# A change to a kernel

A Trainium2 kernel in raw Bass. Each change is traced through the code before it is run; then its result is given, and at the end why.

## The inputs

From the reference program:

~~~python
D_MODEL = 1024
BATCH = 1
SEQ = 1024
DEPTH = 1
DEC_BATCH = 8
DEC_SEQ = 1
PAST_LEN = 1024
PAGE_SIZE = 128
MIX_WIDTH = D_MODEL
FOX_HEADS = 8
FOX_HEAD_DIM = 64
FOX_WIDTH = FOX_HEADS * FOX_HEAD_DIM
GDN_HEADS = 4
GDN_HEAD_DIM = 128
GDN_WIDTH = GDN_HEADS * GDN_HEAD_DIM
GDN_CONV = 4
GDN_CHUNK = 64
FFN_DIM = 2816
FFN_CONV = 3
Q_BLOCK = 128
EPS = 1e-6
NEG_BIG = -1e30
FORGET_BIAS_INIT = 2.0
IN_SECTIONS = (FOX_WIDTH, FOX_WIDTH, FOX_WIDTH, FOX_HEADS,
               GDN_WIDTH, GDN_WIDTH, GDN_WIDTH, GDN_HEADS, GDN_HEADS, GDN_WIDTH)
IN_WIDTH = sum(IN_SECTIONS)
SPLIT_POINTS = tuple(sum(IN_SECTIONS[:i + 1]) for i in range(len(IN_SECTIONS) - 1))
GDN_QKV_SPLIT = (GDN_WIDTH, 2 * GDN_WIDTH)
kernel_name = 'fox_gdn_parallel_heads_convffn_step'
~~~

The reference program's inputs, by name, type and shape:

~~~text
x_prompt: float32 [1, 1024, 1024]
x_sample: float32 [8, 1, 1024]
cache_k: float32 [1, 80, 128, 8, 64]
cache_v: float32 [1, 80, 128, 8, 64]
cache_logf: float32 [1, 80, 128, 8]
state_gdn: float32 [1, 8, 4, 128, 128]
state_gdn_conv: float32 [1, 8, 3, 1536]
state_ffn_conv: float32 [1, 8, 2, 2816]
page_table: int32 [8, 8]
norm_mix: float32 [1, 1024]
w_in: float32 [1, 1024, 3600]
b_forget: float32 [1, 8]
gdn_a_log: float32 [1, 4]
gdn_dt_bias: float32 [1, 4]
w_gdn_conv: float32 [1, 4, 1536]
gdn_out_norm: float32 [1, 128]
w_out: float32 [1, 1024, 1024]
norm_ffn: float32 [1, 1024]
w_up: float32 [1, 1024, 5632]
w_ffn_conv: float32 [1, 3, 2816]
b_ffn_conv: float32 [1, 2816]
w_down: float32 [1, 2816, 1024]
norm_final: float32 [1024]
~~~

## The kernel

This version passes the check below. Parts that the changes do not touch are left out, as marked.

~~~python
from contextlib import ExitStack
import concourse.bass as bass
from concourse import mybir
ALU = mybir.AluOpType
ACT = mybir.ActivationFunctionType
AX = mybir.AxisListType
F32 = mybir.dt.float32
F32R = mybir.dt.float32r
I32 = mybir.dt.int32
RMAX = bass.bass_isa.ReduceOp.max
ds = bass.ds
P = 128
# ... lines 13 to 17 left out
TOK = SEQ + DEC
GRP = TOK // 3
NG = TOK // GRP
FH, FD = 8, 64
FW = FH * FD
GH, GD = 4, 128
GW = GH * GD
PAGES = 8
TAPS = 4
EXT = (TAPS - 1) + SEQ + TAPS * DEC
CONV = EXT - (TAPS - 1)
# ... lines 29 to 34 left out
NEG_BIG = -1e30
# ... lines 36 to 38 left out
STEPS = 4
# ... lines 40 to 45 left out
class OnChip:
    def __init__(self, sem, mixer_sem, sb, ps, x_dram, mix_dram, gate_dram, gdn_dram, a_dram, t_dram, ident, ones,
                 head_ones, head_rows, row_of, later, causal, level_mask, block_mask, norms, gconv, fconv, out_norm, logf_n,
                 beta_n, gcum_n, page_ids, dec_bias, dec_gates):
        self.sem = sem
# ... lines 51 to 56 left out
        self.gdn_dram = gdn_dram
# ... lines 58 to 83 left out
PAIR = 2
# ... lines 85 to 89 left out
class FirstPair:
    def __init__(self, ahead, sem):
# ... lines 92 to 95 left out
        self.qkv = [take(3 * CONV).rearrange("p (y n) -> p y n", y=3) for _ in range(PAIR)]
        self.gc_row = [take(SEQ) for _ in range(PAIR)]
        self.beta_row = [take(SEQ) for _ in range(PAIR)]
        self.z_silu = [take(TOK) for _ in range(PAIR)]
        self.s_dec = [take(SEQ) for _ in range(PAIR)]
        self.rows_loaded, self.k_loaded, self.v_loaded, self.q_loaded, self.s_loaded, self.z_loaded = (
            [sem(f"g_{n}_loaded{h}") for h in range(PAIR)] for n in ("rows", "k", "v", "q", "s", "z"))
# ... lines 103 to 105 left out
def program(nc, t):
# ... lines 107 to 110 left out
    def mixer_sem(name):
        mixer_sems.append(nc.alloc_semaphore(name))
# ... lines 113 to 119 left out
    with stack:
# ... lines 121 to 124 left out
        gdn_dram = nc.dram_tensor("gdn_scratch", [GH, 4, P, CONV], F32, kind="Internal").ap()
# ... lines 126 to 146 left out
        v = OnChip(sem, mixer_sem, sb, ps, x_dram, mix_dram, gate_dram, gdn_dram, a_dram, t_dram, ident, ones, head_ones, head_rows, row_of,
# ... lines 148 to 151 left out
        first = FirstPair(ahead, sem)
        past_loaded = [mixer_sem("past_loaded_sync"), mixer_sem("past_loaded_gpsimd")]
        with ExitStack() as act_scope:
# ... lines 155 to 159 left out
            with ExitStack() as scope:
                tiles = Tiles(t, v, scope)
# ... lines 162 to 179 left out
def norm_and_gates(nc, t, v, past_loaded, tiles, gate_w):
    with ExitStack() as scope:
# ... lines 182 to 230 left out
        def _(sp):
            sp.dma_start(wg_raw[:, :, 0:FH], w_view[:, :, C_FF:C_FF + FH]).then_inc(wg_loaded, 16)
            sp.dma_start(wg_raw[:, :, FH:], w_view[:, :, C_GA:C_GA + 2 * GH]).then_inc(wg_loaded, 16)
# ... lines 234 to 247 left out
            sp.dma_start(bias[R_A:R_A + GH, :], t["gdn_dt_bias"].rearrange("a h -> h a")).then_inc(b_loaded, 16)
            sp.dma_start(coef[R_A:R_A + GH, :], t["gdn_a_log"].rearrange("a h -> h a")).then_inc(b_loaded, 16)
# ... lines 250 to 394 left out
        def _(dve):
            def copy_out(n):
                dve.wait_ge(x_turned, n + 1)
                width = P if n < NBLK else DEC
                for half in range(2):
                    src = ps[:, 2 * (n % 2) + half].rearrange("p (k t) -> p k t", k=4)[:, :, 0:width]
# ... lines 401 to 436 left out
            dve.tensor_copy(v.gconv[:].rearrange("p k n -> p (k n)"), ps[:, 5, 0:28 * 3 * GH])
# ... lines 438 to 441 left out
            for g in range(NG):
                ins = dve.tensor_scalar(y[:, g * GRP:(g + 1) * GRP], ps[0:GROWS, GATE_BANK[g], 0:GRP], bias[:], sign[:], ALU.add, ALU.mult)
# ... lines 444 to 458 left out
            for r, n in ((R_F, FH), (R_A, GH), (R_B, GH)):
# ... lines 460 to 464 left out
                else:
                    at = 64 if r == R_A else 96
                    out = dsel[r:r + n, at:at + 32].rearrange("p (h b) -> p h b", h=GH)
                    a = g_row.unsqueeze(1).broadcast_to([n, GH, DEC])
                    b = v.ident[r:r + n, r:r + n].unsqueeze(2).broadcast_to([n, GH, DEC])
# ... lines 470 to 484 left out
            for half in range(2):
                rows_n = ps[:, 3 + half, 0:4 * GROWS].rearrange("p (c r) -> p c r", c=4)
                dve.tensor_copy(v.logf_n[:, 4 * half:4 * half + 4, :], rows_n[:, :, R_F:R_F + FH])
                dve.tensor_copy(v.beta_n[:, 4 * half:4 * half + 4, :], rows_n[:, :, R_B:R_B + GH])
            dve.tensor_copy(v.gcum_n[:], ps[:, 5, 0:256].rearrange("p (c r) -> p c r", c=NBLK)[:, :, 0:GH])
            dve.tensor_copy(v.logf_n[0:DEC, NBLK, :], ps[0:DEC, 5, 256 + R_F:256 + R_F + FH]).then_inc(gates_out, 1)
        @block.scalar
        def _(act):
# ... lines 493 to 509 left out
            def upper(r, first=0, end=KC):
                cols = RANGES[r][1]
                for k in range(first, end):
                    act.wait_ge(normed, KC * r + k + 1)
                    act.activation(v.hi[:, k, cols], tmp[:, k % TSLOTS, 0:cols.stop - cols.start], ACT.Copy).then_inc(high, 1)
# ... lines 515 to 521 left out
            for a, n, c in GATE_COLS:
                ins = act.activation(wg_hi[:, :, c:c + n], wg_raw[:, :, a:a + n], ACT.Copy)
            ins.then_inc(wg_split, 1)
            for n in range(NBLK + 1):
# ... lines 526 to 529 left out
                if n == 5:
                    tiles.load(act, 0)
# ... lines 532 to 536 left out
            tiles.split(act, 0)
            factor(2)
            save(1)
            tiles.load(act, 1)
            upper(1)
            tiles.evacuate_fox(act, 0, 0)
            tiles.split(act, 1)
# ... lines 544 to 553 left out
            tiles.evacuate_fox(act, 0, 1)
            act.wait_ge(gate_ready, 1)
            act.activation(gate[R_B:R_B + 32, :], gate[R_B:R_B + 32, :], ACT.Exp).then_inc(beta_ready, 1)
            tiles.evacuate_fox(act, 0, 2)
            for q in range(3, 6):
                tiles.evacuate_fox(act, q // NG, q % NG)
            act.wait_ge(dec_copied, 1)
            act.activation(v.dec_gates[:, 0], v.dec_gates[:, 0], ACT.Exp).then_inc(eg_done, 1)
            for q in range(6, EARLY_PIECES):
                tiles.evacuate_fox(act, q // NG, q % NG, refill=q < EARLY_PIECES - 1)
            act.wait_ge(x_saved, 48)
class Count:
    def __init__(self, sem, per=0):
        self.sem, self.per = sem, per
def need(eng, c, j, n):
    value = j * c.per + n
    if value > 0:
        eng.wait_ge(c.sem, value)
FOX_COL = {"v": C_FV, "k": C_FK, "q": C_FQ}
# ... lines 573 to 598 stand in the diff
    for n in range(3):
        for g in range(NG):
            at["w", n, g] = r
            r += 1
    for j in range(STEPS):
        for slot in range(-1, NBLK):
            for part, pos in enumerate("abc"):
                for n, g in pieces.get((j, slot, pos), ()):
                    at["w", n, g] = r
                    r += 1
                if slot in L2_SLOT:
                    at["l2", j, L2_SLOT.index(slot), part] = r
                    r += 1
            if slot == TAIL_SLOT:
# ... lines 613 to 615 left out
PIECES = piece_places()
RING_AT = ring_counts(PIECES)
def ring_bank(r):
    return r % 2 if r < EARLY_PIECES else 5 + r % 2
class Tiles:
    def __init__(self, t, v, scope):
# ... lines 622 to 625 left out
        self.qT, self.kT, self.vT = (v.sb(n, [P, TOK], F32, scope) for n in ("qT", "kT", "vT"))
# ... lines 627 to 630 left out
        self.piece_done = v.mixer_sem("m_piece_done")
        self.piece_out = v.mixer_sem("m_piece_out")
    def load(self, act, n):
        kind, j = kind_of(n)
        col = (FOX_COL.get(kind) or GDN_COL.get(kind) or 0) + j * P
# ... lines 636 to 638 left out
    def split(self, act, n):
# ... lines 640 to 642 left out
        act.activation(self.w_hi[:, n % 2], self.w_raw[:], ACT.Copy).then_inc(self.w_split_hi, 1)
    def split_lo(self, pool, n):
        pool.wait_ge(self.w_split_hi, n + 1)
        pool.tensor_tensor(self.w_lo[:, n % 2], self.w_raw[:], self.w_hi[:, n % 2].bitcast(F32), ALU.subtract).then_inc(self.w_split_lo, 1)
    def project(self, pe, n, g):
# ... lines 648 to 650 left out
        if r >= 2:
            pe.wait_ge(self.piece_out, r - 1)
        for k in range(KC):
            mm = split_piece(pe, v.ps[:, ring_bank(r), 0:GRP], self.w_hi[:, n % 2, k], self.w_lo[:, n % 2, k],
                             v.hi[:, k, g * GRP:(g + 1) * GRP], v.lo[:, k, g * GRP:(g + 1) * GRP],
                             k, k == 0, k == KC - 1)
        mm.then_inc(self.piece_done, 1)
    def refill(self, act, n, g):
        if n + 2 >= NTILES:
# ... lines 660 to 664 left out
    def evacuate_fox(self, act, n, g, refill=True):
        r = RING_AT["w", n, g]
        dst = {"v": self.vT, "k": self.kT, "q": self.qT}[kind_of(n)[0]]
        act.wait_ge(self.piece_done, r + 1)
        act.activation(dst[:, g * GRP:(g + 1) * GRP], self.v.ps[:, ring_bank(r), 0:GRP], ACT.Copy).then_inc(self.piece_out, 1)
# ... lines 670 to 681 left out
PAST = STEPS * DEC
LAST_WEIGHED = 2
def fox(nc, t, v, tiles, front, first):
    with ExitStack() as scope:
# ... lines 686 to 688 left out
        qT, kT, vT = tiles.qT, tiles.kT, tiles.vT
        def blocks(ap):
            return ap.rearrange("p (c i) -> p c i", i=P)
        ext = sb("gdn_ext", [P, 2, EXT])
# ... lines 693 to 697 left out
        ck_row = sb("ck_row", [P, 2, SEQ])
        diag = front[:, SEQ:SEQ + 4 * P].rearrange("p (a h n) -> p a h n", a=2, h=2)
        prob = sb("prob", [P, 2, 2, SEQ])
        probT = sb("probT", [P, 2, NBLK, P])
        v_past = sb("v_past", [P, 2, PAGES, P])
        v_sum = sb("v_sum", [P, DEC, P])
# ... lines 704 to 709 stand in the diff
        rdiag = blocks(sqr[0:2 * NBLK, 0:SEQ])
        small = sb("fox_small", [P, 812])
        off = [0]
        def sm(n):
            off[0] += n
            assert off[0] <= 812
# ... lines 716 to 727 left out
        def count(name, per):
            return Count(v.mixer_sem("m_" + name), per)
        piece_done, piece_out = tiles.piece_done, tiles.piece_out
        nat_turned, nat_out, nat_stored = count("nat_turned", 1), count("nat_out", 2), count("nat_stored", 64)
        dec_cols, self_done, kv_out = count("dec_cols", 1), count("self_done", 1), count("kv_out", 1)
        q_wide_done, q_wide_out = count("q_wide_done", 1), count("q_wide_out", 2)
        ck_loaded, diag_ready = count("ck_loaded", 16), count("diag_ready", NBLK)
        qk_done, scored = count("qk_done", 2 * NROUND), count("scored", 2 * NROUND)
        expd, p_turned = count("expd", 2 * NBLK), count("p_turned", 2 * NBLK)
        p_out_a, p_out_b = count("p_out_a", COPIES), count("p_out_b", COPIES)
        pv_done, pv_out = count("pv_done", NBLK), count("pv_out", NBLK)
        rinv_ready, r_turned, rdiag_ready = count("rinv_ready", 1), count("r_turned", 1), count("rdiag_ready", 1)
        r_wide, normed, mix_stored = count("r_wide", 1), count("normed", 1), count("mix_stored", 16)
        k_loaded = [count(f"kpast_loaded{i}", 0) for i in range(2)]
        v_loaded = [count(f"vpast_loaded{i}", 0) for i in range(2)]
# ... lines 743 to 752 stand in the diff
        def settle(eng, name):
            eng.sem_inc(passed[name], 1)
        NP_ = t["cache_k"].shape[1]
        def evacuated(eng, kind, j):
            eng.wait_ge(piece_out, RING_AT["w", tile_of(kind, j), NG - 1] + 1)
        block = scope.enter_context(nc.Block())
        @block.sync
        def _(sp):
# ... lines 761 to 766 left out
            def load_past(n, dst, cache, pages, loaded):
                j = n // DEC
                for g, page in enumerate(pages):
# ... lines 770 to 781 left out
                need(sp, normed, j, 1)
                settle(sp, "sp")
                sp.dma_start(v.mix_dram[j][:, 0:SEQ], mix_out).then_inc(mix_stored.sem, 16)
            def store_dec(j):
                need(sp, dec_out, j, 1)
                settle(sp, "sp")
# ... lines 788 to 803 stand in the diff
            for n in range(PAST + DEC):
                j, b = divmod(n, DEC)
                if n < PAST:
                    need(sp, k_used, 0, n - 1)
                    held[n] = pages_of(n)
                    load_k(n, held[n])
                if b == 0 and 0 < j < STEPS:
                    load_ck(j)
                if b == 2 and 0 < j < STEPS:
                    store_mix(j - 1)
                if b == 6 and 0 < j < STEPS:
# ... lines 815 to 820 left out
            sp.wait_ge(mix_stored.sem, 16 * STEPS)
            sp.wait_ge(dec_stored.sem, 16 * STEPS)
        @block.tensor
        def _(pe):
            def project(j, slot, pos):
                for n, g in PIECES.get((j, slot, pos), ()):
                    tiles.project(pe, n, g)
            def l2_sums(j, slot, part):
                if slot not in L2_SLOT:
                    return
                y = L2_SLOT.index(slot)
                r, w = RING_AT["l2", j, y, part], CONV // NG
                need(pe, sq_ready, j, y + 1)
                pe.wait_ge(piece_out, r - 1)
                pe.matmul(ps[:, ring_bank(r), 0:w], v.ones[:], sqr[:, part * w:(part + 1) * w], start=True, stop=True).then_inc(piece_done, 1)
            def turn_tail(j):
                r = RING_AT["tail", j]
                need(pe, conv_done, j, 3)
                pe.wait_ge(piece_out, r - 1)
                for y in range(3):
                    mm = pe.transpose(ps[0:TAPS - 1 + DEC, ring_bank(r), y * P:(y + 1) * P], tail[:, y], v.ident[:])
# ... lines 842 to 884 left out
            def turn_v(j):
                evacuated(pe, "v", j)
                need(pe, scored, j, 0)
                for c in range(NBLK):
                    pe.transpose(ps[:, c // 4, (c % 4) * P:(c % 4 + 1) * P], vT[:, c * P:(c + 1) * P], v.ident[:])
            def turn_k(j):
# ... lines 891 to 893 left out
                mm.then_inc(nat_turned.sem, 1)
            def prologue(j):
                if j < STEPS:
# ... lines 897 to 899 left out
                if j < STEPS:
# ... lines 901 to 905 left out
                if j < STEPS:
# ... lines 907 to 913 left out
                    need(pe, dec_cols, j, 1)
# ... lines 915 to 917 left out
                    pe.transpose(ps[0:DEC, 7, P:2 * P], vT[:, SEQ:TOK], v.ident[:])
# ... lines 919 to 922 left out
                if j:
                    need(pe, rdiag_ready, j - 1, 1)
                    if j < STEPS:
                        need(pe, kv_out, j, 1)
                    need(pe, pv_out, j - 1, NBLK)
                    for half, bank in enumerate((7, 4)):
                        mm = pe.matmul(ps[:, bank, 0:512], v.head_rows[:], rdiag[:, 4 * half:4 * half + 4].rearrange("u c q -> u (c q)"), start=True, stop=True)
                    mm.then_inc(r_wide.sem, 1)
            def slot(j, i):
# ... lines 932 to 949 left out
            for j in range(STEPS + 1):
                prologue(j)
                for i in range(NBLK):
                    if j < STEPS:
                        slot(j, i)
# ... lines 955 to 957 left out
        def _(act):
            def evacuate_gdn(n, g):
                kind, j = kind_of(n)
                r = RING_AT["w", n, g]
                y = GDN_KINDS.index(kind)
                act.wait_ge(piece_done, r + 1)
                if g == 0:
# ... lines 965 to 977 stand in the diff
                    if n_ < GRP:
                        new = e[:, TAPS - 1 + SEQ:].rearrange("p (b i) -> p b i", b=DEC)[:, :, TAPS - 1]
                        ins = act.activation(new, src[:, n_:GRP], ACT.Copy)
                    ins.then_inc(piece_out, 1)
                tiles.refill(act, n, g)
            def pieces_out(j, slot, pos):
                for n, g in PIECES.get((j, slot, pos), ()):
                    if kind_of(n)[0] in FOX_COL:
                        if g == 0:
                            need(act, nat_turned, j, 1)
                            need(act, dec_cols, j, 1)
                            need(act, self_done, j, 1)
                        tiles.evacuate_fox(act, n, g)
                    else:
                        evacuate_gdn(n, g)
            def rstd_out(j, slot, part):
                if slot not in L2_SLOT:
                    return
                y = L2_SLOT.index(slot)
                r, w = RING_AT["l2", j, y, part], CONV // NG
                act.wait_ge(piece_done, r + 1)
                act.activation(sqr[:, part * w:(part + 1) * w], ps[:, ring_bank(r), 0:w], ACT.Copy).then_inc(piece_out, 1)
# ... lines 1000 to 1004 left out
            def store_tail(j):
# ... lines 1006 to 1008 left out
                act.activation(tail_rows[:].rearrange("p y n -> p (y n)"), ps[0:TAPS - 1 + DEC, ring_bank(r), 0:3 * P], ACT.Copy).then_inc(piece_out, 1)
                tp = t["new_gdn_conv_prompt"][0, 0].rearrange("i (y n) -> i y n", y=3)
                ts = t["new_gdn_conv_sample"][0, :, TAPS - 2, :].rearrange("b (y n) -> b y n", y=3)
                act.wait_ge(piece_out, r + 1)
# ... lines 1013 to 1021 left out
            def probs_out(j, i, h):
                n = min(4, i + 1)
                need(act, p_turned, j, 2 * i + h + 1)
                act.activation(probT[:, h, 0:n], ps[:, 2, 0:n * P].rearrange("p (c i) -> p c i", c=n), ACT.Copy).then_inc(p_out_a.sem, 1)
            def values_out(j, i):
# ... lines 1027 to 1029 left out
                act.activation(mix[:, i * P:(i + 1) * P], ps[:, 4, 0:P], ACT.Copy).then_inc(pv_out.sem, 1)
            def tap0(j, y):
                need(act, ctx_in, j, y + 1)
                if y == 0:
                    need(act, nat_stored, j, 64)
                    need(act, y_stored[0], j, 0)
                if y == 1:
                    need(act, y_stored[1], j, 0)
                if y == 2:
                    need(act, y_stored[2], j, 0)
                    need(act, mix_stored, j, 0)
                act.activation(conv[:, y], ext[:, y % 2, 0:CONV], ACT.Copy, scale=conv_j[:, y, 0:1]).then_inc(tap_done.sem, 1)
# ... lines 1042 to 1045 left out
                act.activation(sqr[:], conv[:, y], ACT.Square).then_inc(sq_ready.sem, 1)
            def store_mix(j):
                need(act, normed, j, 1)
                act.dma_start(v.mix_dram[j][:, 0:SEQ], mix_out).then_inc(mix_stored.sem, 16)
            def store_dec(j):
                need(act, dec_out, j, 1)
# ... lines 1052 to 1057 stand in the diff
                act.activation(score[:, b], score[:, b], ACT.Exp).then_inc(dexp.sem, 1)
            def exp_factors(j):
                need(act, fsub_ready, j, 1)
                act.activation(factors, factors, ACT.Exp).then_inc(factors_ready.sem, 1)
            def prologue(j):
                if j:
                    values_out(j - 1, NBLK - 1)
                if j < STEPS:
                    need(act, nat_turned, j, 1)
                    act.activation(v_nat[:, 0:4], ps[:, 0].rearrange("p (c i) -> p c i", c=4), ACT.Copy)
                    need(act, y_stored[0], j, 0)
                    act.activation(k_nat[:, 0:4], ps[:, 2].rearrange("p (c i) -> p c i", c=4), ACT.Copy).then_inc(nat_out.sem, 1)
                    pieces_out(j, -1, "a")
                    need(act, q_wide_done, j, 1)
                    act.activation(q_wide[:, 0:4], ps[:, 2].rearrange("p (c i) -> p c i", c=4), ACT.Copy).then_inc(q_wide_out.sem, 1)
# ... lines 1073 to 1083 left out
                if j:
                    need(act, l2_out, j - 1, 2)
                    store(j - 1, 1, conv[:, 1])
            def slot(j, i):
# ... lines 1088 to 1105 left out
                if i == 3:
                    tap0(j, 2)
                    for y in range(2):
                        need(act, conv_done, j, y + 1)
                        act.activation(conv[:, y], conv[:, y], ACT.Silu)
                    act.drain()
                    square(j, 0)
                rstd_out(j, i, 2)
                if i == TAIL_SLOT:
                    store_tail(j)
# ... lines 1116 to 1133 stand in the diff
                        exp_decode(NBLK * j + i)
                    if j == STEPS and i == 1:
                        store_mix(j - 1)
                    if j and i == 1:
                        exp_factors(j - 1)
            store_dec(STEPS - 1)
            for c in (*y_stored, nat_stored, tail_stored):
                need(act, c, STEPS, 0)
        @block.gpsimd
        def _(pool):
            for s in range(2):
                ins = pool.memset(ext[:, s, 0:TAPS - 1], 0.0)
            ins.then_inc(ext_zeroed, 1)
            tiles.split_lo(pool, 4)
            def make_diag(j, i):
# ... lines 1149 to 1151 left out
                if before >= 0:
                    bj, bi = divmod(before, NBLK)
# ... lines 1154 to 1157 left out
                need(pool, dexp, 0, n + 1)
                need(pool, v_loaded[n % 2], 0, 128 * (n // 2 + 1))
                vb = v_past[:, n % 2].rearrange("p g (h d) -> p (g h) d", h=2)
                probs = score[:, n % DEC].rearrange("p g h -> p (g h)")
                pool.tensor_tensor(vb, vb, probs.unsqueeze(2).broadcast_to([P, 2 * PAGES, FD]), ALU.mult).then_inc(v_weighed.sem, 1)
            def all_max(j):
# ... lines 1164 to 1170 stand in the diff
                    make_diag(j, 1)
                for i in range(NBLK):
                    n = NBLK * j + i
                    if j and i == 0:
# ... lines 1175 to 1182 stand in the diff
        def _(dve):
            def score_round(j, i, p):
                r = ROUND_AT[i, p]
                rest = 512 if p < rounds_of(i) - 1 else i * P
                a = 512 * p
                for h in range(2):
# ... lines 1189 to 1192 left out
                    first = -NEG_BIG if p == 0 else part0[:, u:u + 1]
# ... lines 1194 to 1196 left out
                    if rest > a:
                        part = (part0, part1)[p][:, u:u + 1]
                        ins = dve.tensor_tensor_reduce(out=prob[:, i % 2, h, a:rest], in0=ps[:, h, 0:rest - a], in1=ck_row[:, h, a:rest],
                                                       scale=-SCALE, scalar=first, op0=ALU.add, op1=ALU.min, accum_out=part)
                        first = part
                    if p == rounds_of(i) - 1:
# ... lines 1203 to 1207 left out
                        ins = dve.tensor_tensor_reduce(out=prob[:, i % 2, h, i * P:(i + 1) * P], in0=ps[:, h, i * P - a:(i + 1) * P - a],
                                                       in1=diag[:, i % 2, h], scale=-SCALE, scalar=first, op0=ALU.add, op1=ALU.min,
# ... lines 1210 to 1279 left out
            def context(j, y):
                e = ext[:, y % 2]
                decode = e[:, TAPS - 1 + SEQ:].rearrange("p (b i) -> p b i", b=DEC)
                evacuated(dve, GDN_KINDS[y], j)
                dve.tensor_copy(decode[:, :, 0:3], conv_j[:, y, 4:28].rearrange("p (b i) -> p b i", b=DEC)).then_inc(ctx_in.sem, 1)
                if y == 0 and j:
                    dve.wait_ge(piece_out, RING_AT["tail", j - 1] + 1)
                dve.tensor_copy(tail[:, y, 0:3], e[:, SEQ:SEQ + 3])
                dve.tensor_copy(tail[:, y, 3:3 + DEC], decode[:, :, TAPS - 1])
            def taps(j, y):
                need(dve, tap_done, j, y + 1)
                for i in range(1, TAPS):
                    if i > 1:
                        dve.drain()
                    ins = dve.scalar_tensor_tensor(out=conv[:, y], in0=ext[:, y % 2, i:i + CONV], scalar=conv_j[:, y, i:i + 1], in1=conv[:, y],
                                                   op0=ALU.mult, op1=ALU.add)
                ins.then_inc(conv_done.sem, 1)
# ... lines 1297 to 1299 left out
            def prologue(j):
# ... lines 1301 to 1303 left out
                if j < STEPS:
                    if j:
                        need(dve, conv_done, j, 0)
# ... lines 1307 to 1311 left out
                    dve.tensor_copy(v_dec[:, j % 2], vT[:, SEQ:TOK])
                    dve.tensor_tensor(qk_self, qT[:, SEQ:TOK], kT[:, SEQ:TOK], ALU.mult).then_inc(dec_cols.sem, 1)
                    need(dve, nat_turned, j, 1)
                    dve.tensor_copy(v_nat[:, 4:8], ps[:, 1].rearrange("p (c i) -> p c i", c=4))
                    need(dve, y_stored[0], j, 0)
# ... lines 1317 to 1376 left out
def gdn(nc, t, v, first, space):
    with ExitStack() as scope:
# ... lines 1379 to 1387 left out
        qkv = first.qkv + [sb(f"g_qkv{h}", [P, 3, CONV])[:] for h in second_pair]
        z_silu = first.z_silu + [sb(f"g_z{h}", [P, TOK])[:] for h in second_pair]
# ... lines 1390 to 1430 left out
        def count(name, per):
            return [Count(v.mixer_sem(f"g_{name}{s}"), per) for s in range(PAIR)]
# ... lines 1433 to 1435 left out
        q_loaded, s_loaded, z_loaded = loads("q_loaded", first.q_loaded), loads("s_loaded", first.s_loaded), loads("z_loaded", first.z_loaded)
# ... lines 1437 to 1442 left out
        a_stored, a_loaded = Count(v.mixer_sem("g_a_stored"), 16 * PAIR), Count(v.mixer_sem("g_a_loaded"), 16 * NB)
        solved, t_stored, t_loaded = Count(v.mixer_sem("g_solved"), 1), Count(v.mixer_sem("g_t_stored"), 16), Count(v.mixer_sem("g_t_loaded"), 16 * NB)
        z_done, z_out, xy_done, xy_out = count("z_done", 6), count("z_out", 6), count("xy_done", 6), count("xy_out", 6)
# ... lines 1446 to 1476 left out
        def _(sp):
            def load_first(s, h):
                sp.dma_start(gc_row[h], v.gate_dram[R_A + h:R_A + h + 1, :].broadcast_to([P, SEQ])).then_inc(rows_loaded[h].sem, 16)
                sp.dma_start(beta_row[h], v.gate_dram[R_B + h:R_B + h + 1, :].broadcast_to([P, SEQ])).then_inc(rows_loaded[h].sem, 16)
                sp.dma_start(qkv[h][:, 1], v.gdn_dram[h, 1]).then_inc(k_loaded[h].sem, 16)
            def load_rest(s, h):
                sp.dma_start(qkv[h][:, 2], v.gdn_dram[h, 2]).then_inc(v_loaded[h].sem, 16)
                sp.dma_start(qkv[h][:, 0], v.gdn_dram[h, 0]).then_inc(q_loaded[h].sem, 16)
                sp.dma_start(blocks(s_dec[h]), t["state_gdn"][0, :, h:h + 1].rearrange("b a k e -> k (b a) e")).then_inc(s_loaded[h].sem, 16)
                sp.dma_start(z_silu[h], v.gdn_dram[h, 3][:, 0:TOK]).then_inc(z_loaded[h].sem, 16)
# ... lines 1487 to 1518 left out
            for pair in range(PAIRS):
# ... lines 1520 to 1525 left out
                if pair == 0:
                    for s, h in heads(0):
                        need(sp, o_ready[s], 0, 1)
                        sp.dma_start(v.mix_dram[GH + h], oT[s]).then_inc(mix_stored[s].sem, 16)
# ... lines 1530 to 1533 left out
        def _(pe):
# ... lines 1535 to 1542 left out
            def turn_v(pair, s, h, bank):
                need(pe, v_loaded[h], 0, 16)
                turn(bank, blocks(qkv[h][:, 2, 0:SEQ])).then_inc(v_turned[s].sem, 1)
            def turn_k(pair, s, h, bank):
                need(pe, k_loaded[h], 0, 16)
                turn(bank, blocks(qkv[h][:, 1, 0:SEQ])).then_inc(k_turned[s].sem, 1)
            def keys_keys(pair, s, h, bank):
                need(pe, k_scaled_ready[s], pair, 1)
                per_chunk(bank, blocks(qkv[h][:, 1, 0:SEQ]), blocks(k_scaled[h])).then_inc(kk_done[s].sem, 1)
            def keys_queries(pair, s, h, bank):
                need(pe, q_loaded[h], 0, 16)
                per_chunk(bank, blocks(qkv[h][:, 1, 0:SEQ]), blocks(qkv[h][:, 0, 0:SEQ])).then_inc(qk_done[s].sem, 1)
            def products_32(pair):
                for s, h in heads(pair):
                    need(pe, t_out[s], pair, 2)
                    for c in range(NBLK):
                        for p in range(2):
# ... lines 1560 to 1562 left out
                            if c == NBLK - 1:
                                mm.then_inc(z_done[s].sem, 1)
# ... lines 1565 to 1575 left out
            def products_64(pair):
                even, odd = level_blocks(6, 0)
                for s, h in heads(pair):
                    need(pe, xy_out[s], pair, 4)
                    for hf in range(2):
# ... lines 1581 to 1583 left out
                        mm.then_inc(z_done[s].sem, 1)
# ... lines 1585 to 1591 left out
            def products_16(pair):
                for s, h in heads(pair):
                    need(pe, level_ready[s], pair, 1)
                    need(pe, x0_ready[s], pair, 1)
                    for hf in range(2):
                        for c in range(4 * hf, 4 * hf + 4):
                            mm = pe.matmul(ps[:, 4 * s + hf, (c % 4) * P:(c % 4 + 1) * P], masked_a[pair][s][:, c], inv[s][:, c], start=True, stop=True)
                        mm.then_inc(z_done[s].sem, 1)
# ... lines 1600 to 1718 left out
        def _(act):
# ... lines 1720 to 1755 left out
            def product_out_32(pair, s, p):
# ... lines 1757 to 1759 left out
                act.activation(z_mat[pair][s][odd, :, even], ps[odd, 4 * s + p, 0:256].rearrange("p (c i) -> p c i", c=NBLK), ACT.Copy).then_inc(z_out[s].sem, 1)
            def product_out_64(pair, s, hf):
# ... lines 1762 to 1764 left out
                act.activation(z_mat[pair][s][odd, 4 * hf:4 * hf + 4, even], ps[odd, 4 * s + hf, 0:256].rearrange("p (c i) -> p c i", c=4), ACT.Copy).then_inc(z_out[s].sem, 1)
# ... lines 1766 to 1772 left out
            for pair in range(PAIRS):
# ... lines 1774 to 1792 left out
                for c in range(NBLK):
                    for s, h in heads(pair):
                        need(act, vn_done[s], pair, c + 1)
                        need(act, oc_done[s], pair, c)
                        act.activation(v_new[s][:], ps[:, 3 * s, 0:GD], ACT.Copy).then_inc(vn_out[s].sem, 1)
                    for s, h in heads(pair):
                        need(act, oc_done[s], pair, c + 1)
                        act.activation(oT[s][:, c * P:(c + 1) * P], ps[:, 3 * s + 2, 0:P], ACT.Copy).then_inc(oc_out[s].sem, 1)
# ... lines 1801 to 1806 left out
                if pair == PAIRS - 1:
                    for i in range(2):
                        act.wait_ge(space.wo_loaded[i], 16)
                        act.activation(space.w_hi[:, i], space.w_raw[:, i], ACT.Copy).then_inc(space.wo_hi, 1)
# ... lines 1811 to 1816 left out
        def _(pool):
# ... lines 1818 to 1831 left out
            for s, h in heads(1):
                need(pool, k_loaded[h], 0, 16)
                need(pool, rows_loaded[h], 0, 32)
                pool.tensor_tensor(k_scaled[h], qkv[h][:, 1, 0:SEQ], beta_row[h], ALU.mult).then_inc(k_scaled_ready[s].sem, 1)
# ... lines 1836 to 1848 left out
        def _(dve):
# ... lines 1850 to 1887 left out
            def decay_queries(pair, s, h):
                need(dve, eg_row_ready[s], pair, 1)
                need(dve, qk_done[s], pair, 1)
                dve.tensor_tensor(qkv[h][:, 0, 0:SEQ], qkv[h][:, 0, 0:SEQ], eg_row[h], ALU.mult).then_inc(q_ready[s].sem, 1)
# ... lines 1892 to 1955 left out
            for s, h in heads(0):
                need(dve, k_loaded[h], 0, 16)
                dve.tensor_tensor(k_scaled[h], qkv[h][:, 1, 0:SEQ], beta_row[h], ALU.mult).then_inc(k_scaled_ready[s].sem, 1)
# ... lines 1959 to 2048 left out
def feed_forward(nc, t, v, space):
    with ExitStack() as scope:
# ... lines 2051 to 2074 left out
        conv_done, silu_done, gate_zeroed = v.sem("gate_conv_done"), v.sem("gate_silu_done"), v.sem("gate_zeroed")
        tail_ready, tail_turned, tail_out, tail_stored = v.sem("gt_ready"), v.sem("gt_turned"), v.sem("gt_out"), v.sem("gt_stored")
        ctx_copied = v.sem("gate_ctx_copied")
        KEPT, SLOTS, PASSES, COLS = 4, 4, KC // 2, 2
        UNITS, ROT = FT // 2, FT // 2 - 2
        PIECES = COLS * NG
# ... lines 2081 to 2087 left out
        y_sums, y_rstd_ready, y_turned, y_stored = v.sem("y_sums"), v.sem("y_rstd"), v.sem("y_turned"), v.sem("y_stored")
# ... lines 2089 to 2108 left out
        def _(sp):
# ... lines 2110 to 2151 left out
            for n in range(NBLK + 1):
                sp.wait_ge(y_out[n % 2], n // 2 + 1)
                if n < NBLK:
                    sp.dma_start(t["y_prompt"][0, n * P:(n + 1) * P], act_t[:, 8 + n, 0:D]).then_inc(y_stored, 16)
                else:
                    sp.dma_start(t["y_sample"].rearrange("b a d -> (b a) d"), act_t[0:DEC, 8 + n, 0:D]).then_inc(y_stored, 16)
            sp.wait_ge(ctx_copied, 16)
            sp.wait_ge(y_stored, 16 * (NBLK + 1))
# ... lines 2160 to 2185 left out
        def _(pe):
# ... lines 2187 to 2218 left out
            for g in range(NG):
                if g == 2:
                    pe.wait_ge(sums_out, 1)
                pe.matmul(ps[:, 6 + g % 2, 0:GRP], v.ones[:], total[:, group(g)], start=True, stop=True).then_inc(sums_done, 1)
# ... lines 2223 to 2240 left out
            def down_piece(c, u, j, k):
                n, m, g = UNITS * c + u, j // NG, j % NG
                kk, slot = 2 * u + k, act_slot(c, 2 * u + k)
# ... lines 2244 to 2302 left out
            pe.wait_ge(down_totalled, PIECES * PASSES)
# ... lines 2304 to 2312 left out
        def _(act):
            act.sem_inc(tail_stored, 32)
            def split_out(n):
# ... lines 2316 to 2318 left out
                act.activation(w_hi[:, n % 2], w_raw[:, n % 2], ACT.Copy).then_inc(wo_hi, 1)
            def split_up(f, i):
# ... lines 2321 to 2325 left out
                act.activation(w_hi[:, i], w_raw[:, i], ACT.Copy).then_inc(wu_hi, 1)
            for k in ORDER:
                if k < 6:
                    act.wait_ge(mix_loaded[k], 16)
                act.activation(mix_hi[:, k], mix_tile(k), ACT.Copy).then_inc(mix_hi_ready, 1)
            act.wait_ge(mix_lo_ready, KC)
            for n in range(KC):
                for g in range(NG):
                    act.wait_ge(x_added, NG * n + g + 1)
                    act.activation(v.hi[:, n, group(g)], xT[:, n, group(g)], ACT.Copy, scale=v.norms[:, n, 1:2]).then_inc(x_hi, 1)
# ... lines 2336 to 2343 left out
            for g in range(NG):
                act.wait_ge(sums_done, g + 1)
                act.activation(rstd[:, group(g)], ps[:, 6 + g % 2, 0:GRP], ACT.Ln, scale=1.0 / D, bias=EPS).then_inc(sums_out, 1)
            act.drain()
            act.activation(rstd, rstd, ACT.Exp, scale=-0.5).then_inc(rstd_ready, 1)
            def channel_tile(f):
                act.wait_ge(conv_done, f + 1)
                act.activation(y, y, ACT.Silu).then_inc(silu_done, 1)
# ... lines 2352 to 2358 left out
            def high_down(n):
                act.wait_ge(wd_loaded[n % SLOTS], 16 * (n // SLOTS) + 16)
                if n >= SLOTS:
                    c, u = (n - SLOTS) // UNITS, (n - SLOTS) % UNITS
                    act.wait_ge(down_done if u == UNITS - 1 else wd_used, PIECES * (c + 1) if u == UNITS - 1 else (UNITS - 1) * c + u + 1)
                act.activation(unit_slot(w_hi, n), unit_slot(w_raw, n), ACT.Copy).then_inc(wd_hi, 1)
            def kept(g):
                act.wait_ge(piece_done, 2 * NG * FT - NG + g + 1)
                for k in range(KEPT):
                    act.activation(v.hi[:, k, group(g)], act_t[:, k, group(g)], ACT.Copy).then_inc(kept_hi, 1)
            def high_unit(c, u):
                r = rotated(c, u)
                if r >= 2:
                    b, w = (r - 2) // ROT, (r - 2) % ROT + 2
                    act.wait_ge(down_done if w == UNITS - 1 else wd_used, PIECES * (b + 1) if w == UNITS - 1 else (UNITS - 1) * b + w + 1)
                slot = act_slot(c, 2 * u)
                act.activation(v.hi[:, slot:slot + 2], act_t[:, 2 * u:2 * u + 2], ACT.Copy).then_inc(rot_hi, 1)
            def scaled(c):
                for j in range(PIECES):
# ... lines 2378 to 2382 left out
                    act.activation(x2(k)[:, cols], x2(k)[:, cols], ACT.Copy, scale=v.norms[:, k, 2:3]).then_inc(x_scaled, 1)
# ... lines 2384 to 2420 left out
        def _(dve):
# ... lines 2422 to 2429 left out
            def add(n, g):
                dve.wait_ge(out_done, NG * n + g + 1)
                x = xT[:, n, group(g)]
                dve.tensor_tensor(x, x, ps[:, NG * (n % 2) + g, 0:GRP], ALU.add).then_inc(x_added, 1)
# ... lines 2434 to 2447 left out
            def gated_tile(f):
# ... lines 2449 to 2466 left out
                ins.then_inc(conv_done, 1)
# ... lines 2468 to 2487 left out
            def low_unit(c, u):
                dve.wait_ge(rot_hi, rotated(c, u) + 1)
                slot = act_slot(c, 2 * u)
                dve.tensor_tensor(v.lo[:, slot:slot + 2], act_t[:, 2 * u:2 * u + 2], v.hi[:, slot:slot + 2].bitcast(F32), ALU.subtract).then_inc(rot_lo, 1)
# ... lines 2492 to 2497 left out
            for c in range(PASSES):
# ... lines 2499 to 2504 left out
                for j in range(PIECES):
                    q, x = PIECES * c + j, x2(COLS * c + j // NG)[:, group(j % NG)]
                    dve.wait_ge(down_done, q + 1)
                    dve.tensor_tensor(x, x, ps[:, bank(c, j), 0:GRP], ALU.add).then_inc(down_added, 1)
# ... lines 2509 to 2543 left out
~~~

## The check

Each version is built for the chip and then run in the instruction-level simulator with its race detector on. The run must end, and the outputs must be finite and agree with the reference within bounds. A version can fail by a data race, a semaphore race, a deadlock, NaN or inf, wrong values, a read of memory that it has not written, or a refusal by the build. The simulator fills memory that was never written with NaN and refuses most reads of bytes that still belong to an earlier tile. The race detector takes semaphore waits and drains, with what follows from them, as order. Queue order serves between TensorE's matmuls and transposes, except in the row-tile case below; on another engine it does not order a compute instruction's write after an earlier compute instruction's read, whatever the distance. It also counts as data races, when nothing orders them, two engines on one PSUM bank and 32-partition quadrant, reads included; two matmuls from different row tiles of one tiling mode into one bank and quadrant; and two Pool instructions in which different Q7 cores both read or both write the same 16 partitions, the cores being counted from each operand's start partition. A wait on an engine's compute instruction covers its earlier compute instructions. Most reads of SBUF or PSUM bytes last written under another tensor's name are refused, padding included.

## Change 1, to the kernel above

~~~diff
--- before.py
+++ after.py
@@ -573,26 +573,28 @@
 GDN_COL = {"gq": C_GQ, "gk": C_GK, "gv": C_GV, "gz": C_GZ}
 FOX_KINDS, GDN_KINDS = ("v", "k", "q"), ("gq", "gk", "gv", "gz")
 NTILES = 28
+FIRST_Z = NTILES - GH
 def tile_of(kind, j):
     if kind in FOX_COL:
-        return FOX_KINDS.index(kind) if j == 0 else 7 * j + FOX_KINDS.index(kind)
-    return 3 + 7 * j + GDN_KINDS.index(kind)
+        return 6 * j + FOX_KINDS.index(kind)
+    return FIRST_Z + j if kind == "gz" else 3 + 6 * j + GDN_KINDS.index(kind)
 def kind_of(n):
     if n < 3:
         return FOX_KINDS[n], 0
-    j, i = divmod(n - 3, 7)
-    return (GDN_KINDS[i], j) if i < 4 else (FOX_KINDS[i - 4], j + 1)
-PIECE_PLACE = ((-1, "a"), (-1, "b"), (0, "a"), (0, "b"), (1, "a"), (1, "b"), (2, "a"), (2, "b"), (3, "a"), (3, "b"),
-               (4, "a"), (4, "b"), (5, "a"), (5, "b"), (5, "c"), (6, "a"), (6, "b"), (6, "c"), (7, "a"), (7, "b"), (7, "c"))
+    if n >= FIRST_Z:
+        return "gz", n - FIRST_Z
+    j, i = divmod(n - 3, 6)
+    return (GDN_KINDS[i], j) if i < 3 else (FOX_KINDS[i - 3], j + 1)
+GDN_PLACES = ((-1, "a"), (-1, "b"), (0, "a"), (0, "b"), (1, "a"), (1, "b"), (2, "a"), (2, "b"), (3, "a"))
+FOX_PLACES = ((4, "a"), (4, "b"), (5, "a"), (6, "a"), (6, "b"), (6, "c"), (7, "a"), (7, "b"), (7, "c"))
+Z_PLACES = ((3, "b"), (4, "a"), (4, "b"), (5, "a"), (5, "b"), (5, "c"), (6, "a"), (6, "b"), (6, "c"), (7, "a"), (7, "b"), (7, "c"))
 EARLY_PIECES = 9
 L2_SLOT, TAIL_SLOT = (4, 6), 5
 def piece_places():
     pieces = {}
     for j in range(STEPS):
-        for k, (slot, pos) in enumerate(PIECE_PLACE):
-            n = 3 + 7 * j + k // NG
-            if n < NTILES:
-                pieces.setdefault((j, slot, pos), []).append((n, k % NG))
+        for k, (slot, pos) in enumerate(GDN_PLACES + (FOX_PLACES if j < STEPS - 1 else Z_PLACES)):
+            pieces.setdefault((j, slot, pos), []).append((3 + 6 * j + k // NG, k % NG))
     return pieces
 def ring_counts(pieces):
     at, r = {}, 0
@@ -704,6 +706,7 @@
         k_past = sb("k_past", [P, 2, PAGES, P])
         mix = sb("mix", [P, SEQ])
         mix_out = conv[:, 2, 0:SEQ]
+        z_rows = [vT[:], ext[:, 1, TAPS - 1:TAPS - 1 + TOK], ext[:, 0, TAPS - 1:TAPS - 1 + TOK], vT[:]]
         kv_dec = sb("kv_dec", [DEC, 2, P])
         tail = sb("conv_tail", [P, 3, TAPS - 1 + DEC])
         tail_rows = sb("conv_tail_rows", [TAPS - 1 + DEC, 3, P])
@@ -743,10 +746,11 @@
         k_used, dsub_ready, dexp, v_weighed, v_summed = (count(n, DEC) for n in ("kpast_used", "dsub_ready", "dexp", "v_weighed", "v_summed"))
         dmax_all, fsub_ready, factors_ready, den_ready, dval_done = (count(n, 1) for n in ("dmax_all", "fsub_ready", "factors_ready", "den_ready", "dval_done"))
         dec_out, dec_stored = count("dec_out", 1), count("dec_stored", 16)
-        ctx_in, tap_done, conv_done, conv_silu = count("ctx_in", 3), count("tap_done", 3), count("conv_done", 3), count("conv_silu", 2)
+        ctx_in, tap_done, conv_done, conv_silu = count("ctx_in", 3), count("tap_done", 3), count("conv_done", 3), count("conv_silu", 1)
         sq_ready, rs_ready, l2_out = count("sq_ready", 2), count("rs_ready", 2), count("l2_out", 2)
         tail_out, tail_stored = count("tail_out", 1), count("tail_stored", 32)
         y_stored = [count(f"gdn_stored{y}", 16) for y in range(4)]
+        z_done = count("z_silu", 1)
         ext_zeroed = v.mixer_sem("m_ext_zeroed")
         ctx_copied = v.mixer_sem("m_ctx_copied")
         passed = {e: v.mixer_sem("m_passed_" + e) for e in ("dve", "pool", "sp")}
@@ -788,16 +792,19 @@
                 sp.dma_start(v.mix_dram[j][:, SEQ:TOK], dec_mix[:, j % 2]).then_inc(dec_stored.sem, 16)
             def load_first_pair():
                 sp.wait_ge(piece_done, RING_AT["w", NTILES - 1, NG - 1] + 1)
-                for c in y_stored:
+                for c in y_stored[0:3]:
                     need(sp, c, PAIR, 0)
                 for h in range(PAIR):
                     sp.dma_start(first.gc_row[h], v.gate_dram[R_A + h:R_A + h + 1, :].broadcast_to([P, SEQ])).then_inc(first.rows_loaded[h], 16)
                     sp.dma_start(first.beta_row[h], v.gate_dram[R_B + h:R_B + h + 1, :].broadcast_to([P, SEQ])).then_inc(first.rows_loaded[h], 16)
                     sp.dma_start(first.qkv[h][:, 1], v.gdn_dram[h, 1]).then_inc(first.k_loaded[h], 16)
+                for h in range(PAIR):
                     sp.dma_start(first.qkv[h][:, 2], v.gdn_dram[h, 2]).then_inc(first.v_loaded[h], 16)
+                    sp.dma_start(first.qkv[h][:, 0], v.gdn_dram[h, 0]).then_inc(first.q_loaded[h], 16)
                 for h in range(PAIR):
-                    sp.dma_start(first.qkv[h][:, 0], v.gdn_dram[h, 0]).then_inc(first.q_loaded[h], 16)
                     sp.dma_start(blocks(first.s_dec[h]), t["state_gdn"][0, :, h:h + 1].rearrange("b a k e -> k (b a) e")).then_inc(first.s_loaded[h], 16)
+                need(sp, y_stored[3], STEPS, 0)
+                for h in range(PAIR):
                     sp.dma_start(first.z_silu[h], v.gdn_dram[h, 3][:, 0:TOK]).then_inc(first.z_loaded[h], 16)
             load_ck(0)
             held = {}
@@ -965,13 +972,19 @@
                     if y == 0:
                         act.wait_ge(ext_zeroed, 1)
                         need(act, conv_done, j, 0)
-                    if y == 1:
-                        need(act, y_stored[3], j, 0)
-                    if y >= 2:
-                        need(act, conv_done, j, y - 1)
+                    if y == 2:
+                        need(act, conv_done, j, 1)
+                    if y == 3 and j in (1, 2):
+                        need(act, conv_done, STEPS - 1, j + 1)
+                    if y == 3 and j == 0:
+                        need(act, nat_turned, STEPS - 1, 1)
+                        need(act, dec_cols, STEPS - 1, 1)
+                        need(act, self_done, STEPS - 1, 1)
+                    if y == 3 and j == 3:
+                        need(act, y_stored[3], 1, 0)
                 src, a, e = ps[:, ring_bank(r), 0:GRP], g * GRP, ext[:, y % 2]
                 if y == 3:
-                    act.activation(e[:, TAPS - 1 + a:TAPS - 1 + a + GRP], src, ACT.Copy).then_inc(piece_out, 1)
+                    act.activation(z_rows[j][:, a:a + GRP], src, ACT.Copy).then_inc(piece_out, 1)
                 else:
                     n_ = min(GRP, SEQ - a)
                     ins = act.activation(e[:, TAPS - 1 + a:TAPS - 1 + a + n_], src[:, 0:n_], ACT.Copy)
@@ -1052,6 +1065,11 @@
                 act.dma_start(v.mix_dram[j][:, SEQ:TOK], dec_mix[:, j % 2]).then_inc(dec_stored.sem, 16)
             def store(j, y, src):
                 act.dma_start(v.gdn_dram[j, y][:, 0:src.shape[-1]], src).then_inc(y_stored[y].sem, 16)
+            def silu_z(h):
+                act.activation(z_rows[h], z_rows[h], ACT.Silu).then_inc(z_done.sem, 1)
+            def store_z(h):
+                need(act, z_done, h, 1)
+                store(h, 3, z_rows[h])
             def exp_decode(n):
                 j, b = divmod(n, DEC)
                 need(act, dsub_ready, 0, n + 1)
@@ -1116,18 +1134,25 @@
                 if i == 5:
                     need(act, conv_done, j, 3)
                     act.activation(conv[:, 2], conv[:, 2], ACT.Silu).then_inc(conv_silu.sem, 1)
-                    z = ext[:, 1, TAPS - 1:TAPS - 1 + TOK]
-                    act.activation(z, z, ACT.Silu).then_inc(conv_silu.sem, 1)
+                    if j == STEPS - 1:
+                        silu_z(0)
                     square(j, 1)
-                    need(act, conv_silu, j, 2)
+                    need(act, conv_silu, j, 1)
                     store(j, 2, conv[:, 2])
-                    store(j, 3, z)
+                    if j == STEPS - 1:
+                        store_z(0)
                 if i == 6:
                     need(act, l2_out, j, 1)
                     store(j, 0, conv[:, 0])
             tiles.split(act, 4)
             for j in range(STEPS + 1):
                 prologue(j)
+                if j == STEPS:
+                    act.drain()
+                    for h in range(1, GH):
+                        silu_z(h)
+                    for h in range(1, GH):
+                        store_z(h)
                 for i in range(NBLK):
                     if j < STEPS:
                         slot(j, i)
@@ -1164,7 +1189,6 @@
                 need(pool, dsub_ready, j, DEC)
                 settle(pool, "pool")
                 pool.partition_all_reduce(d_all.rearrange("p b h -> p (b h)"), lane_max[:, j % 2].rearrange("p b h -> p (b h)"), P, RMAX).then_inc(dmax_all.sem, 1)
-            SPLIT_AT = {0: 5, 1: 6, 3: 7, 4: 8, 5: 9, 6: 10, 7: 11}
             for j in range(STEPS + 1):
                 if j < STEPS:
                     make_diag(j, 0)
@@ -1175,8 +1199,10 @@
                         all_max(j - 1)
                     if j < STEPS and i + 2 < NBLK:
                         make_diag(j, i + 2)
-                    if j < STEPS and i in SPLIT_AT and SPLIT_AT[i] + 7 * j < NTILES:
-                        tiles.split_lo(pool, SPLIT_AT[i] + 7 * j)
+                    for pos in "abc":
+                        for tile, g in PIECES.get((j, i, pos), ()):
+                            if g == NG - 1 and tile + 2 < NTILES:
+                                tiles.split_lo(pool, tile + 2)
                     if 0 <= n - 1 < PAST - LAST_WEIGHED:
                         weigh(n - 1)
         @block.vector
~~~

### Trace

1. The diff in order.
- Tile numbering: `FIRST_Z` = 24, `tile_of`, `kind_of`, three place tuples and `piece_places`. These set the ring index and banks of every piece.
- `z_rows`: vT, ext[1], ext[0], vT for z heads 0 to 3.
- `conv_silu` goes from 2 to 1 per step, and `z_done` is new.
- `load_first_pair`: the first waits cover `y_stored[0:3]`, the loads are reordered, and a wait for `y_stored[3]` ≥ 64 precedes the z loads.
- `evacuate_gdn`: waits and destination for y == 3.
- `silu_z` and `store_z` are new helpers.
- Slot 5 and the start of step 4 on ScalarE: silu and stores of z.
- Pool: `SPLIT_AT` is replaced by a walk of `PIECES`.

2. Numbering. Fox tiles are 0-2, 6-8, 12-14 and 18-20. The gq/gk/gv tiles are 3-5, 9-11, 15-17 and 21-23, and z is 24-27. `kind_of(23)`: divmod(20, 6) = (3, 2), giving gv, 3. `kind_of(18)`: (2, 3), giving v, 3. `kind_of(24)` gives gz, 0. All are inverse to `tile_of`. Steps 0-2 hold 9 + 9 places, so tiles 3+6j to 8+6j. Step 3 holds 9 + 12 places, so tiles 21 to 27. Every tile gets three pieces, in rising order.

3. Ring. `ring_counts` walks the same dictionary, so the indices follow. Step 0, slot 4 gives v g0, l2 a, v g1, l2 b, l2 c; slot 5 gives v g2, then the tail. Positions b and c of slot 5 are used only in step 3, and the old tuple used them too. PE and ScalarE both look pieces up by `(j, slot, pos)`, and both wait by ring index. The full slot bodies are left out, but no position is new to them.

4. Pool splits. Tile 3 ends at (0, a), giving split 5 in slot 0. Tile 4 ends at (1, b): split 6. Tile 5 ends at (3, a): split 7. Tile 6 ends at (5, a): split 8. Tile 7 ends at (6, c): split 9. Tile 8 ends at (7, c): split 10. In step 1, tile 9 gives 11. In step 3, tiles 21 to 25 give 23 to 27, and tile 26 stops at `tile + 2 < NTILES`. With the earlier split of 4, none is skipped or repeated. No last piece lies in slot -1, which the Pool loop does not visit. Each split waits for `w_split_hi` n + 1. Reuse of w_lo is guarded in the partly hidden `split`/`refill`, whose per-tile rule is unchanged.

5. Are the ext buffers free for gq, gk and gv? The wait on `y_stored[3]` for y == 1 is gone. In steps 0-2 z no longer enters ext[1]. Its last readers are tap0, context and taps of y = 1 in the previous step. The y == 0 piece waits `conv_done` ≥ 3j, which covers them. For y == 2, `conv_done` ≥ 3j + 1 follows the last reader of ext[0]. Both hold.

6. z1 into ext[1] at (5, a): the wait is 3·3 + 2 = 11, the taps of y = 1 in step 3. ScalarE's own read in tap0 comes before it through `tap_done`, so the write after a read on one engine is ordered by more than the queue. z2 into ext[0] at (6, a) waits for 12, the y = 2 taps. Columns 3 to 1034 lie within EXT = 1059.

7. z0 into vT at (3, b). Readers of step 3's vT are turn_v (before turn_k's increment of `nat_turned`), the DVE copies before `dec_cols`, and the PE transpose of the decode columns. The waits are `nat_turned` 4, `dec_cols` 4 and `self_done` 4, the same trio that guards a fox refill in `pieces_out`. The line that increments `self_done` is left out. v of the next step now arrives in slot 4 rather than 5, under that same trio.

8. z3 into vT at (7, a) waits `y_stored[3]` ≥ 1·16. The only DMA on that semaphore so far is `store_z(0)`, issued in slot 5. The other three are issued later on the same engine, so the wait cannot be met by another transfer. The full 16 means the data has been read and landed, as the Trainium skill's DMA page says of completion counts.

9. Read after write on ScalarE: silu_z(0) in slot 5 reads what three evacuations wrote, the last at (4, b), ring x. Does anything order them? l2 b is x + 1 and l2 c is x + 2. PE waits `piece_out` ≥ x + 1 before l2 c, and ScalarE waits for `piece_done` of l2 c in `rstd_out(j, 4, 2)`. So evacuation x has completed before silu_z(0). The g0 and g1 pieces are earlier still.

10. For z1 to z3, `act.drain()` stands after prologue(4) and before the three silus, which orders evacuations up to (7, c). Each `store_z(h)` waits `z_done` ≥ h + 1; the silus run in the order 0, 1, 2, 3. The source width is TOK in every row, matching the later load of `[:, 0:TOK]`. Operands are SBUF fp32 on ScalarE, which is legal.

11. `conv_silu` now has one increment per step and a wait of j + 1. The store of conv[:, 2] stays guarded. No other printed line waits on it.

12. ScalarE progress in step 3. The wait for 11 at slot 5 was already met by the slot 3 loop, which waits `conv_done` for y + 1 = 2. The wait for 12 in slot 6 is already met by slot 5's `need(act, conv_done, j, 3)`. The wait at slot 7 needs only a DMA issued in slot 5. No cycle arises here.

13. SP progress. `load_first_pair` now blocks until the last piece, at (7, c) of step 3 instead of (4, b), and then until all z stores, those of heads 1 to 3 issued after ScalarE's prologue(4). Could SP still owe a past K load that step 3 needs? The call lies in left-out lines 815 to 820 or after the loop. If called before `load_k(31)`, the decode in slot 7 would never get its keys and prologue(4) would not come: a deadlock. If called once n ≥ 32, K loads are all issued. Printed lines give the last `store_mix` and `store_dec` to ScalarE, which suggests that SP is occupied with this late job at the end. The place stays open, and with it the order against the last V loads.

14. The destinations in `first` also lie in a region whose definition is left out. The wait follows the true last projection through `RING_AT["w", 27, 2]`, so reuse of projection operands stays guarded. The DRAM z rows of heads 0 and 1 are read after count 64; heads 2 and 3 are covered by ScalarE's final `need(act, c, STEPS, 0)`.

15. Weighing. Numbering, ring, splits, buffer reuse and same-engine order close on printed lines, apart from the left-out lines named in steps 3, 4 and 7. The riskiest new access is the in-place silu of z0 in vT, closed by the l2 c chain through `piece_out` and `piece_done`; z3's overwrite is closed by the wait for 16. What remains is a possible hang from SP's later blocking point, whose call site is not shown. The forecast is a pass, with deadlock as the main alternative.

Verdict before the run: it passes the check (chance of passing: 76 in 100).

### Result

The version passed the check. It also gave the right result on a Trainium2 chip.

## Why change 1 passed

A near version failed with a data race:

~~~text
RaceCondition: Single-core race (core 0)
READ(vT) without proper synchronization with prior op WRITE(vT) which is Activation instruction #514, but this READ is only synchronized with Activation instructions through #513.
Prior Instruction I-9680 : ACT Activation wait:S[m_piece_done]>=112 out=[dt.float32@vT_set+688:[[1032, 128], [1, 344]]] in=[dt.float32@ps_set+3072:[[4096, 128], [1, 344]], 0, 1, 0] func=ActivationFunctionType.Copy  update:S[m_piece_out]++1
Current Instruction I-9689 : ACT Activation out=[dt.float32@vT_set:[[1032, 128], [1, 1032]]] in=[dt.float32@vT_set:[[1032, 128], [1, 1032]], 0, 1, 0] func=ActivationFunctionType.Silu  update:S[m_z_silu]++1
~~~

From that version to this one:

~~~diff
--- before.py
+++ after.py
@@ -1149,4 +1149,5 @@
                 prologue(j)
                 if j == STEPS:
+                    act.drain()
                     for h in range(1, GH):
                         silu_z(h)
~~~

The easiest place to break is the start of step 4 on ScalarE. `Z_PLACES` ends at `(7, "c")`, so the last piece of head 3's z has ring index 111 and is the last of all 112 ring uses. `evacuate_gdn` writes it to `z_rows[3]`, which is `vT[:]`, and `silu_z(3)` then reads the whole row in place on the same engine.

The two-deep ring orders the evacuations up to index 109: before ring use r PE waits for `piece_out` ≥ r - 1, which covers the evacuation of r - 2, and ScalarE then waits on `piece_done`. No later ring use exists to cover index 111. The added `act.drain()` before the three silus does.

The near version lacks only that line. Its message names this pair: the write after `S[m_piece_done]>=112`, starting at column 688 = 2·344, and the `Silu` over all 1032 columns of `vT`, synchronised only through #513 while the write is #514.

The deciding rule is the check's: waits and drains give order, while queue order on ScalarE does not make this read safe. Head 0 needs no drain, because the third l2 sum of slot 4 brings its last evacuation under a `piece_out` and `piece_done` chain.

The trace in hindsight. The forecast was right. Step 10 decided it: "`act.drain()` stands after prologue(4) and before the three silus", which is exactly the line the near version lacks. Step 15 ranked z0's silu as riskiest, while the near run broke at z3's, which step 10 had closed. Step 13 left the call site of `load_first_pair` open, on left-out lines, and the pass settles that it causes no hang in this version. Step 14 on the region behind `first`, step 7 on `self_done`, and step 4 on the slot reuse in `split`/`refill` also leaned on left-out lines; the run reported no fault there.

To carry over. When the work that consumes a ring of buffers is moved to the end of a kernel, check the last evacuations separately: a same-engine reader that was ordered by later ring waits needs its own drain or wait once no later ring use follows.
